# A change to a kernel

A Trainium2 kernel in Tile for eight cores. Each change is traced through the code before it is run; then its result is given, and at the end why.

## The inputs

From the reference program:

~~~python
D_MODEL = 1024
BATCH = 1
SEQ = 512
DEPTH = 1
CTX_LEN = 256
GRID_W = 64
W_R = 1280
H_R = 5
BW = W_R // H_R
LRU_C = 8.0
CONV_R = 4
CONV_R_LEFT = 2
W_G = 1024
H_G = 8
GC = W_G // H_G
CHUNK = 128
D_FF = 2816
N_MOD = 6
EPS = 1e-6
OFF_RX = 0
OFF_RG = OFF_RX + W_R
OFF_U = OFF_RG + W_R
OFF_V = OFF_U + W_G
OFF_GR = OFF_V + W_G
OFF_GG = OFF_GR + D_MODEL
N_IN = OFF_GG + D_MODEL
kernel_name = "hybrid_rglru_gmlp_convffn_diffusion_block"
_first_inputs = setup_float32
_narrow_inputs = setup_float32
~~~

The reference program's inputs, by name, type and shape, before any split over the cores:

~~~text
x: bfloat16 [1, 512, 1024]
c: bfloat16 [1, 1024]
ctx: bfloat16 [1, 256, 1024]
c_ctx: bfloat16 [1024]
w_mod: bfloat16 [1, 1024, 6144]
b_mod: bfloat16 [1, 6144]
g_norm1: bfloat16 [1, 1024]
w_in: bfloat16 [1, 1024, 6656]
conv_w: bfloat16 [1, 4, 1280]
conv_b: bfloat16 [1, 1280]
lru_lam: bfloat16 [1, 2, 1280]
lru_wa: bfloat16 [1, 2, 5, 256, 256]
lru_ba: bfloat16 [1, 2, 1280]
lru_wx: bfloat16 [1, 2, 5, 256, 256]
lru_bx: bfloat16 [1, 2, 1280]
g_v: bfloat16 [1, 1024]
w_s: bfloat16 [1, 8, 128, 128]
b_s: bfloat16 [1, 128, 8]
w_pr: bfloat16 [1, 1280, 1024]
w_pg: bfloat16 [1, 1024, 1024]
w_out: bfloat16 [1, 1024, 1024]
g_norm2: bfloat16 [1, 1024]
w_up: bfloat16 [1, 1024, 5632]
ffn_conv_w: bfloat16 [1, 3, 3, 2816]
ffn_conv_b: bfloat16 [1, 2816]
w_down: bfloat16 [1, 2816, 1024]
g_final: bfloat16 [1024]
~~~

## The kernel

This version passes the check below.

~~~python
from concourse import mybir
import concourse.bass as bass
from concourse.libnrt import PhysicalAddress, get_dma_mask_from_physical, logical_to_physical_core_id
from concourse.masks import make_identity
BF = mybir.dt.bfloat16
F32 = mybir.dt.float32
AF = mybir.ActivationFunctionType
OP = mybir.AluOpType
ET = mybir.EngineType
GROUP = [list(range(8))]
HEAD_SRC = [0, 2, 4, 5, 7]
EPS = 1e-6
NLE = "natural_log_exp_and_others"
UORD = (0, 2, 1, 3)
def input_shard_spec():
    return {}
def kernel(tc, ins, outs):
    nc = tc.nc
    out = outs[0]
    V, S, G, T, SY = nc.vector, nc.scalar, nc.gpsimd, nc.tensor, nc.sync
    def send(dst, src, name, **kw):
        with tc.collective(replica_groups=GROUP, shared_outs=[dst], sems=1) as cc:
            (recv,) = cc.sems
            n = cc.remote_dma_broadcast_einops(dst, src, remote_sem=recv, **kw)
            cc.wait_inc(recv, n, acquire=[dst])
    with (tc.sbuf_pool(name="sb", bufs=1) as sb, tc.psum_pool(name="ps", bufs=1) as ps,
          tc.manual_schedule(engines={ET.SP, ET.Activation, ET.PE, ET.DVE, ET.Pool})):
        def t(shape, dt, name, tag=None):
            return sb.tile(shape, dt, name=name, tag=tag or name)
        def bank(name):
            return ps.tile([128, 512], F32, name=name, tag="one", bufs=3)
        def bankb(name):
            return ps.tile([128, 1024], BF, name=name, tag="aux", bufs=1)
        def aux(name):
            return ps.tile([128, 512], F32, name=name, tag="aux", bufs=1)
        def big(name):
            return ps.tile([128, 1024], F32, name=name, tag="big", bufs=2)
        crow = t([16, 128], BF, "crow")
        rows = t([56, 128], BF, "rows")
        rows2 = t([17, 128], BF, "rows2")
        ident = t([128, 128], BF, "ident")
        r8 = lambda v: v.rearrange("(k p) -> k p", p=128)
        S.dma_start(out=crow[0:8, :], in_=r8(ins["c"][0]))
        S.dma_start(out=crow[8:16, :], in_=r8(ins["c_ctx"]))
        S.dma_start(out=rows[0:48, :], in_=r8(ins["b_mod"][0]))
        S.dma_start(out=rows[48:56, :], in_=r8(ins["g_norm1"][0]))
        S.preload_act_table_set(NLE)
        def index(eng):
            p = eng.snap(eng.partition_id(), min_val=0, max_val=7)
            h = nc.s_assert_within(eng.snap((p * 5) >> 3), 0, 4, skip_runtime_bounds_check_because="core index is below 8")
            return p, h
        pid, head = index(SY)
        make_identity(nc, ident[:])
        pidg, headg = index(G)
        lrow = t([11, 256], BF, "lrow")
        frow = t([10, 352], BF, "frow")
        bsrow = t([1, 128], BF, "bsrow")
        wsq = t([128, 128], BF, "wsq")
        hs_ = bass.ds(headg * 256, 256)
        G.dma_start(out=lrow[0:4, :], in_=ins["conv_w"][0][:, hs_])
        G.dma_start(out=lrow[4:5, :], in_=ins["conv_b"][0:1, hs_])
        G.dma_start(out=lrow[5:7, :], in_=ins["lru_lam"][0][:, hs_])
        G.dma_start(out=lrow[7:9, :], in_=ins["lru_ba"][0][:, hs_])
        G.dma_start(out=lrow[9:11, :], in_=ins["lru_bx"][0][:, hs_])
        wmA = t([128, 8, 256], BF, "wmA", "W4")
        wmB = t([128, 8, 512], BF, "wmB", "W8")
        xc = t([128, 6, 1024], BF, "xc", "X12")
        xo = t([64, 1024], BF, "xo")
        wr = t([128, 8, 1024], BF, "wr", "W16")
        wa = t([128, 2, 2, 256], BF, "wa")
        wx = t([128, 2, 2, 256], BF, "wx")
        wpr = t([128, 10, 1024], BF, "wpr", "W20")
        wpg = t([128, 8, 1024], BF, "wpg", "P16")
        wmod = ins["w_mod"][0].rearrange("(k p) n -> p k n", p=128)
        win = ins["w_in"][0].rearrange("(k p) n -> p k n", p=128)
        for k in range(0, 8, 4):
            SY.dma_start(out=wmA[:, k:k + 4, :], in_=wmod[:, k:k + 4, bass.ds(pid * 256, 256)])
        for i in range(4):
            SY.dma_start(out=xc[:, 2 + i, :], in_=ins["x"][0][i * 128:(i + 1) * 128, :])
        onesb = t([128, 128], BF, "onesb")
        V.memset(onesb[:], 1.0)
        epst = t([128, 1], F32, "epst")
        V.memset(epst[:], EPS)
        eps4 = t([128, 1], F32, "eps4")
        V.memset(eps4[:], 4 * EPS)
        qt = t([128, 1], F32, "qt")
        V.memset(qt[:], 0.25)
        pxp = [t([128, 776], BF, f"pxp{i}") for i in range(2)]
        for i in range(2):
            V.memset(pxp[i][:], 0.0)
        def warm(n, mov):
            p = bank("warm")
            for j in range(n):
                T.matmul(p[:], onesb[:], mov, start=(j == 0), stop=(j == n - 1))
        warm(4, pxp[0][:, 0:512])
        pc = bankb("pc")
        T.transpose(pc[:, 0:16], crow[:], ident[0:16, 0:16])
        e1 = t([128, 16], F32, "e1")
        S.activation(e1[:], pc[:, 0:16], AF.Exp, scale=-1.0)
        V.tensor_scalar(e1[:], e1[:], 1.0, None, OP.add)
        V.reciprocal(e1[:], e1[:])
        sc = t([128, 2, 8], BF, "sc")
        V.tensor_tensor(sc[:].rearrange("p a b -> p (a b)"), pc[:, 0:16], e1[:], OP.mult)
        def modcol(dst, w, blk, ncol):
            for k in range(8):
                T.matmul(dst, w[:, k, blk * 128:(blk + 1) * 128], sc[:, 0:ncol, k], start=(k == 0), stop=(k == 7))
        warm(4, pxp[0][:, 0:512])
        pm = bank("pm")
        for m in range(2):
            modcol(pm[:, 2 * m:2 * m + 2], wmA, m, 2)
        mA = t([128, 4], F32, "mA")
        V.tensor_copy(mA[:], pm[:, 0:4])
        V.tensor_copy(wr[:, 0, 0:1], mA[:, 0:1])
        gA = t([128, 16, 2], F32, "gA")
        send(gA[:].rearrange("p (r j) c -> p r (j c)", j=2), mA[:], "gA", repeat="R p f -> S p R f")
        prow = bankb("prow")
        T.transpose(prow[:, 0:56], rows[:], ident[0:56, 0:56])
        cols = t([128, 73], F32, "cols")
        lcol = t([128, 2, 12], F32, "lcol")
        warm(16, pxp[0][:, 0:512])
        G.dma_start(out=rows2[0:8, :], in_=r8(ins["g_norm2"][0]))
        G.dma_start(out=rows2[8:16, :], in_=r8(ins["g_final"]))
        G.dma_start(out=rows2[16:17, :], in_=ins["g_v"][0:1, bass.ds(pidg * 128, 128)])
        G.dma_start(out=frow[0:9, :], in_=ins["ffn_conv_w"][0].rearrange("a b c -> (a b) c")[:, bass.ds(pidg * 352, 352)])
        G.dma_start(out=frow[9:10, :], in_=ins["ffn_conv_b"][0:1, bass.ds(pidg * 352, 352)])
        G.dma_start(out=wsq[:], in_=ins["w_s"][0][bass.ds(pidg, 1)].rearrange("o a b -> (o a) b"))
        G.dma_start(out=bsrow[:], in_=ins["b_s"][0][:, bass.ds(pidg, 1)].rearrange("a o -> o a"), allow_slow_non_contiguous=True)
        gpad = [t([128, 10, 66], BF, f"gpad{i}") for i in range(3)]
        for i in range(3):
            G.memset(gpad[i][:], 0.0)
        for k in range(0, 8, 4):
            SY.dma_start(out=wr[:, k:k + 4, 0:256], in_=win[:, k:k + 4, bass.ds(head * 256, 256)])
        for i in range(2):
            SY.dma_start(out=xc[:, i, :], in_=ins["ctx"][0][i * 128:(i + 1) * 128, :])
        for k in range(0, 8, 4):
            SY.dma_start(out=wr[:, k:k + 4, 512:640], in_=win[:, k:k + 4, bass.ds(pid * 128 + 3584, 128)])
        for d in range(2):
            SY.dma_start(out=wa[:, d], in_=ins["lru_wa"][0][d, bass.ds(head, 1)].rearrange("o (k p) j -> p (o k) j", p=128))
            SY.dma_start(out=wx[:, d], in_=ins["lru_wx"][0][d, bass.ds(head, 1)].rearrange("o (k p) j -> p (o k) j", p=128))
        for k in range(0, 8, 4):
            SY.dma_start(out=wr[:, k:k + 4, 640:768], in_=win[:, k:k + 4, bass.ds(pid * 128 + 2560, 128)])
        SY.dma_start(out=xo[:], in_=ins["x"][0][bass.ds(pid * 64, 64), :])
        for k in range(0, 8, 4):
            SY.dma_start(out=wr[:, k:k + 4, 768:1024], in_=win[:, k:k + 4, bass.ds(pid * 256 + 4608, 256)])
        for k in range(0, 8, 4):
            SY.dma_start(out=wr[:, k:k + 4, 256:512], in_=win[:, k:k + 4, bass.ds(head * 256 + 1280, 256)])
        for k in range(0, 8, 2):
            SY.dma_start(out=wmB[:, k:k + 2, :], in_=wmod[:, k:k + 2, bass.ds(pid * 512 + 2048, 512)])
        for k in range(8):
            SY.dma_start(out=wpg[:, k, :], in_=ins["w_pg"][0][k * 128:(k + 1) * 128, :])
        for k in range(10):
            SY.dma_start(out=wpr[:, k, :], in_=ins["w_pr"][0][k * 128:(k + 1) * 128, :])
        ss = t([128, 6], F32, "ss")
        rs1 = t([128, 6], F32, "rs1")
        xs = t([128, 6, 1024], BF, "xs", "X16")
        def square(i, eng):
            if eng is S:
                S.activation(xs[:, i, :], xc[:, i, :], AF.Square, accum_out=ss[:, i:i + 1])
            else:
                V.scalar_tensor_tensor(xs[:, i, :], xc[:, i, :], 1.0, xc[:, i, :], OP.mult, OP.mult, accum_out=ss[:, i:i + 1])
        def rstd(s):
            S.activation(rs1[:, s], ss[:, s], AF.Ln, scale=1.0 / 1024, bias=epst[:])
            S.activation(rs1[:, s], rs1[:, s], AF.Exp, scale=-0.5)
        dg = t([128, 6, 128], BF, "dg")
        def scale(i):
            V.tensor_scalar(dg[:, i, :], ident[:], rs1[:, i:i + 1], None, OP.mult)
        square(2, S)
        square(3, V)
        V.tensor_copy(cols[:, 0:56], prow[:, 0:56])
        square(4, S)
        square(5, V)
        rstd(slice(2, 6))
        for i in range(2, 6):
            scale(i)
        s1 = t([128, 2, 8], F32, "s1")
        V.tensor_tensor(gA[:], gA[:], cols[:, 0:16].unsqueeze(2).to_broadcast([128, 16, 2]), OP.add)
        for c in range(2):
            V.scalar_tensor_tensor(s1[:, c, :], gA[:, 8:16, c], 1.0, cols[:, 48:56], OP.add, OP.mult)
        for i in range(2):
            T.transpose(prow[:, 64 + 12 * i:75 + 12 * i], lrow[:, i * 128:(i + 1) * 128], ident[0:11, 0:11])
        V.tensor_copy(lcol[:, :, 0:11], prow[:, 64:88].rearrange("p (a b) -> p a b", a=2)[:, :, 0:11])
        cdiag = t([128, 8, 128], BF, "cdiag")
        for j in range(4):
            for i in range(2):
                G.tensor_scalar(cdiag[:, 2 * j + i, :], ident[:], lcol[:, i, j:j + 1], None, OP.mult)
        hT = t([128, 8, 768], BF, "hT", "W12")
        ph = [bank(f"phx{k}") for k in range(3)] + [big("phx3"), big("phx5"), aux("phx7")]
        phx = [ph[0][:], ph[1][:], ph[2][:], ph[3][:, 0:512], ph[3][:, 512:1024], ph[4][:, 0:512], ph[4][:, 512:1024], ph[5][:]]
        for k in range(8):
            for i in range(4):
                T.matmul(phx[k][:, i * 128:(i + 1) * 128], xc[:, 2 + i, k * 128:(k + 1) * 128], dg[:, 2 + i, :], start=True, stop=True)
        def evac_x(k):
            dst = hT[:, k, 256:768]
            if k in (0, 2, 5, 7):
                S.activation(dst, phx[k], AF.Identity, scale=s1[:, 0, k:k + 1], bias=gA[:, k, 0:1])
            else:
                V.tensor_scalar(dst, phx[k], s1[:, 0, k:k + 1], gA[:, k, 0:1], OP.mult, OP.add)
        KO = (0, 1, 2, 3, 5, 4, 7, 6)
        for k in KO:
            evac_x(k)
        square(0, S)
        square(1, V)
        rstd(slice(0, 2))
        scale(0)
        scale(1)
        sp = t([128, 2, 2], F32, "sp")
        ab = t([128, 2, 2], F32, "ab")
        S.activation(ab[:], lcol[:, :, 5:7], AF.Abs)
        S.activation(ab[:], ab[:], AF.Exp, scale=-1.0)
        S.activation(ab[:], ab[:], AF.Ln, bias=1.0)
        V.tensor_scalar(sp[:], lcol[:, :, 5:7], -1.0, 0.0, OP.mult, OP.max)
        V.tensor_tensor(sp[:], sp[:], ab[:], OP.add)
        V.tensor_scalar(sp[:], sp[:], -4.0, None, OP.mult)
        hb = t([128, 2, 4], F32, "hb")
        V.tensor_scalar(hb[:], lcol[:, :, 7:11], 0.5, None, OP.mult)
        prx = [bank(f"prx{i}") for i in range(2)]
        for n, k in enumerate(KO):
            for i in range(2):
                T.matmul(prx[i][:], wr[:, k, i * 128:(i + 1) * 128], hT[:, k, 256:768], start=(n == 0), stop=(n == 7))
        phc = [big(f"phc{j}") for j in range(2)]
        for k in range(8):
            for i in range(2):
                T.matmul(phc[k // 4][:, k % 4 * 256 + i * 128:k % 4 * 256 + i * 128 + 128], xc[:, i, k * 128:(k + 1) * 128], dg[:, i, :], start=True, stop=True)
        S.copy(pxp[0][:, 261:773], prx[0][:])
        V.tensor_copy(pxp[1][:, 261:773], prx[1][:])
        for k in (0, 4, 1, 5, 2, 6, 3, 7):
            dst, src = hT[:, k, 0:256], phc[k // 4][:, k % 4 * 256:k % 4 * 256 + 256]
            if k < 4:
                S.activation(dst, src, AF.Identity, scale=s1[:, 1, k:k + 1], bias=gA[:, k, 1:2])
            else:
                V.tensor_scalar(dst, src, s1[:, 1, k:k + 1], gA[:, k, 1:2], OP.mult, OP.add)
        xr = [t([128, 1024], BF, f"xr{i}") for i in range(2)]
        pcx = []
        for i in range(2):
            p = bank(f"pcx{i}")
            for j in range(4):
                T.matmul(p[:], cdiag[:, 2 * j + i, :], pxp[i][:, 259 + j:771 + j], start=(j == 0), stop=(j == 3))
            pcx.append(p)
        prc = [big(f"prc{i}") for i in range(2)]
        for i in range(2):
            for k in range(8):
                T.matmul(prc[i][:, 0:256], wr[:, k, i * 128:(i + 1) * 128], hT[:, k, 0:256], start=(k == 0), stop=(k == 7))
        S.activation(xr[0][:, 256:768], pcx[0][:], AF.Identity, bias=lcol[:, 0, 4:5])
        V.tensor_scalar(xr[1][:, 256:768], pcx[1][:], lcol[:, 1, 4:5], None, OP.add)
        pv = bank("pv")
        def vmm(n):
            for k in range(8):
                T.matmul(pv[:, n * 128:(n + 1) * 128], hT[:, k, 256 + n * 128:384 + n * 128], wr[:, k, 512:640], start=(k == 0), stop=(k == 7))
        S.copy(pxp[0][:, 2:258], prc[0][:, 0:256])
        V.tensor_copy(pxp[1][:, 2:258], prc[1][:, 0:256])
        S.preload_act_table_set("exp_and_others")
        pcc = [big(f"pcc{i}") for i in range(2)]
        for i in range(2):
            for j in range(4):
                T.matmul(pcc[i][:, 0:256], cdiag[:, 2 * j + i, :], pxp[i][:, j:j + 256], start=(j == 0), stop=(j == 3))
        for i in range(2):
            V.tensor_scalar(xr[i][:, 0:256], pcc[i][:, 0:256], lcol[:, i, 4:5], None, OP.add)
        for i in range(2):
            V.tensor_copy(xr[i][:, 768:1024], xr[i][:, 0:256])
        vq = t([128, 512], F32, "vq", "yl")
        vt = t([128, 512], F32, "vt", "rgel")
        vg = t([128, 4, 128], BF, "vg")
        vgf = vg[:].rearrange("p a b -> p (a b)")
        def vgelu2():
            V.scalar_tensor_tensor(vgf, vt[:], 1.0, pv[:], OP.add, OP.mult)
        vss = t([128, 4], F32, "vss")
        vsq = t([128, 4, 128], BF, "vsq", "sq")
        vssg = t([128, 8, 4], F32, "vssg")
        aall = t([128, 4, 768], F32, "aall", "A12")
        gi, a2, a2p = {}, {}, {}
        fcol = t([128, 3, 10], F32, "fcol")
        fdiag = t([128, 9, 128], BF, "fdiag")
        gfd = t([128, 8, 128], BF, "gfd")
        def xmm(p, o):
            for k in range(8):
                T.matmul(p, wr[:, k, o:o + 128], hT[:, k, 256:768], start=(k == 0), stop=(k == 7))
        mt = {}
        def gates_pe(u):
            d, i = u // 2, u % 2
            pp = {}
            for nm, w in (("r", wa), ("i", wx)):
                pp[nm] = p = big("pg" + nm)
                for (o, a, n) in (((512, 256, 512),) if d == 0 else ((0, 256, 512),)):
                    for k in range(2):
                        T.matmul(p[:, o:o + n], w[:, d, k, i * 128:(i + 1) * 128], xr[k][:, a:a + n], start=(k == 0), stop=(k == 1))
            for nm, w in (("r", wa), ("i", wx)):
                for (o, a, n) in (((256, 0, 256),) if d == 0 else ((512, 768, 256),)):
                    for k in range(2):
                        T.matmul(pp[nm][:, o:o + n], w[:, d, k, i * 128:(i + 1) * 128], xr[k][:, a:a + n], start=(k == 0), stop=(k == 1))
            return pp
        def gates(u, pp):
            d, i = u // 2, u % 2
            full = lambda p: p[:, 256:1024] if d == 0 else p[:, 0:768]
            S.activation(aall[:, u, :], full(pp["r"]), AF.Tanh, scale=0.5, bias=hb[:, i, d:d + 1])
            gi[u] = t([128, 768], BF, f"gi{u}")
            S.activation(gi[u][:], full(pp["i"]), AF.Tanh, scale=0.5, bias=hb[:, i, 2 + d:3 + d])
            if u == 1:
                S.activation(vq[:], pv[:], AF.Square, scale=0.044715 ** 0.5)
                V.scalar_tensor_tensor(vt[:], vq[:], 1.0, pv[:], OP.add, OP.mult)
            x0 = 0 if d == 0 else 256
            V.scalar_tensor_tensor(gi[u][:], gi[u][:], 1.0, xr[i][:, x0:x0 + 768], OP.add, OP.mult)
            S.activation(aall[:, u, :], aall[:, u, :], AF.Exp, scale=sp[:, i, d:d + 1], bias=sp[:, i, d:d + 1])
            if u == 1:
                V.tensor_copy(mB[:], pm2[:, 0:4])
                V.tensor_copy(bsb[:], pm2[:, 128:256])
                S.activation(vt[:], vt[:], AF.Tanh, scale=0.7978845608028654)
                vgelu2()
            if d == 0:
                a2p[i] = t([128, 2, 768], F32, f"a2p{i}", ("a2p", "W8")[i])
            a2[u] = a2p[i][:, d, :]
            V.tensor_tensor(a2[u], aall[:, u, :], aall[:, u, :], OP.mult)
        def root(u):
            mt[u] = t([128, 768], BF, f"m{u}", f"m{UORD.index(u)}")
            S.activation(mt[u][:], a2[u], AF.Sqrt, scale=-0.25, bias=qt[:])
        def scan(u, M):
            if M:
                M.tensor_tensor(gi[u][:], gi[u][:], mt[u][:], OP.mult)
            hs[u] = t([128, 768], BF, f"hs{u}")
            if u < 2:
                V.tensor_tensor_scan(hs[u][:], aall[:, u, :], gi[u][:], 0.0, OP.mult, OP.add)
            else:
                V.tensor_tensor_scan(hs[u][:, ::-1], aall[:, u, ::-1], gi[u][:, ::-1], 0.0, OP.mult, OP.add)
        def y_add(i, E):
            E.tensor_tensor(yl[:, i, :], hs[i][:, 256:768], hs[2 + i][:, 0:512], OP.add)
        def y_mul(i, E):
            E.tensor_tensor(sB[:, i].rearrange("p s f -> p (s f)"), yl[:, i, :], rgel[:, i, :], OP.mult)
        hs = {}
        sA = t([128, 8, 3, 64], BF, "sA")
        sB = t([128, 2, 8, 64], BF, "sB")
        ug = t([128, 512], BF, "ug")
        yg = t([128, 4, 128], BF, "yg")
        s2 = t([128, 8], F32, "s2")
        m2h = t([128, 8], F32, "m2h")
        vr = t([128, 4], F32, "vr")
        pp0 = gates_pe(0)
        pf = bankb("pf")
        for i in range(3):
            n = 128 if i < 2 else 96
            T.transpose(pf[0:n, i * 10:i * 10 + 10], frow[:, i * 128:i * 128 + n], ident[0:10, 0:10])
        T.transpose(pf[:, 128:256], wsq[:], ident[:])
        T.transpose(pf[:, 256:273], rows2[:], ident[0:17, 0:17])
        for k in range(8):
            T.transpose(pf[:, 512 + k * 64:576 + k * 64], xo[:, k * 128:(k + 1) * 128], ident[0:64, 0:64])
        for i in range(3):
            n = 128 if i < 2 else 96
            V.tensor_copy(fcol[0:n, i, :], pf[0:n, i * 10:i * 10 + 10])
        V.tensor_copy(cols[:, 56:73], pf[:, 256:273])
        wsT = t([128, 128], BF, "wsT")
        V.tensor_copy(wsT[:], pf[:, 128:256])
        x1 = t([128, 8, 64], F32, "x1")
        V.tensor_copy(x1[:].rearrange("p a b -> p (a b)"), pf[:, 512:1024])
        gates(0, pp0)
        gates(2, gates_pe(2))
        vmm(0)
        vmm(1)
        pp1 = gates_pe(1)
        vmm(2)
        vmm(3)
        pm2 = aux("pm2")
        for m in range(4):
            modcol(pm2[:, m:m + 1], wmB, m, 1)
        T.matmul(pm2[:, 128:256], onesb[0:1, :], bsrow[:], start=True, stop=True)
        mB = t([128, 4], F32, "mB")
        bsb = t([128, 128], BF, "bsb")
        gB = t([128, 32], F32, "gB")
        with tc.collective(replica_groups=GROUP, shared_outs=[gB[:], vssg[:]], sems=2) as cc:
            gates(1, pp1)
            n0 = cc.remote_dma_broadcast_einops(gB[:].rearrange("p (r j) -> p r j", j=4), mB[:], remote_sem=cc.sems[0], repeat="R p f -> S p R f")
            cc.wait_inc(cc.sems[0], n0, acquire=[gB[:]])
            G.tensor_tensor(vsq[:], vg[:], vg[:], OP.mult)
            pp3 = gates_pe(3)
            S.preload_act_table(AF.Sqrt)
            for u in (0, 2, 1):
                root(u)
            scan(0, V)
            G.tensor_tensor(gi[2][:], gi[2][:], mt[2][:], OP.mult)
            V.tensor_reduce(vss[:], vsq[:], mybir.AxisListType.X, OP.add)
            n1 = cc.remote_dma_broadcast_einops(vssg[:], vss[:], remote_sem=cc.sems[1], repeat="R p f -> S p R f")
            cc.wait_inc(cc.sems[1], n1, acquire=[vssg[:]])
        G.tensor_tensor(gB[:], gB[:], cols[:, 16:48], OP.add)
        shb = t([128, 8], BF, "shb")
        G.tensor_copy(shb[:], gB[:, 8:16])
        scan(2, None)
        S.preload_act_table_set("exp_and_others")
        gates(3, pp3)
        scan(1, G)
        G.tensor_tensor(vssg[:, 0:4, :], vssg[:, 0:4, :], vssg[:, 4:8, :], OP.add)
        G.tensor_tensor(vssg[:, 0:2, :], vssg[:, 0:2, :], vssg[:, 2:4, :], OP.add)
        G.tensor_tensor(vr[:], vssg[:, 0, :], vssg[:, 1, :], OP.add)
        pu = bank("pu")
        xmm(pu[:], 640)
        pgt = [bank(f"pgate{j}") for j in range(2)]
        xmm(pgt[0][:], 768)
        xmm(pgt[1][:], 896)
        prg = big("prg")
        for i in range(2):
            xmm(prg[:, i * 512:(i + 1) * 512], 256 + 128 * i)
        S.preload_act_table(AF.Sqrt)
        root(3)
        S.activation(vr[:], vr[:], AF.Sqrt, scale=1.0 / 1024, bias=eps4[:])
        V.reciprocal(vr[:], vr[:])
        S.preload_act_table(AF.Gelu_apprx_tanh)
        rgel = t([128, 2, 512], BF, "rgel2", "rgel")
        yl = t([128, 2, 512], BF, "yl2", "yl")
        for i in range(2):
            S.activation(rgel[:, i, :], prg[:, i * 512:(i + 1) * 512], AF.Gelu_apprx_tanh)
        S.activation(ug[:], pu[:], AF.Gelu_apprx_tanh)
        rB = t([128, 2, 8, 64], BF, "rB", "xr0")
        rA = t([128, 8, 3, 64], BF, "rA", "W4")
        with tc.collective(replica_groups=GROUP, shared_outs=[rB[:], rA[:]], sems=3) as cc:
            y_add(0, G)
            G.tensor_tensor(vg[:], vg[:], vr[:].unsqueeze(2).to_broadcast([128, 4, 128]), OP.mult)
            wout = t([128, 8, 1024], BF, "wout", "X16")
            wup = t([128, 8, 2, 352], BF, "wup", "X12")
            wu = ins["w_up"][0].rearrange("(k p) (g n) -> p k g n", p=128, g=2)
            for k in range(0, 8, 2):
                for g in range(2):
                    SY.dma_start(out=wup[:, k:k + 2, g, :], in_=wu[:, k:k + 2, g, bass.ds(pid * 352, 352)])
            for k in range(8):
                SY.dma_start(out=wout[:, k, :], in_=ins["w_out"][0][k * 128:(k + 1) * 128, :])
            wshr = t([128, 2, 352], BF, "wshr", "pxp0")
            pws = big("pws")
            for g in range(2):
                if g == 1:
                    psx = aux("psx")
                    for n in range(4):
                        T.matmul(psx[:, n * 128:(n + 1) * 128], vg[:, n, :], wsT[:], start=True, stop=True)
                for k in range(8):
                    T.matmul(pws[:, g * 512:g * 512 + 352], shb[:, k:k + 1].to_broadcast([128, 128]), wup[:, k, g, :], start=(k == 0), stop=(k == 7))
            for j in range(2):
                S.activation(sA[:, :, j, :], pgt[j][:].rearrange("p (s f) -> p s f", s=8), AF.Tanh, scale=0.5)
            S.preload_act_table_set(NLE)
            scan(3, V)
            y_mul(0, V)
            y_add(1, V)
            y_mul(1, V)
            V.scalar_tensor_tensor(yg[:], psx[:].rearrange("p (a b) -> p a b", a=4), cols[:, 72:73], bsb[:].unsqueeze(1).to_broadcast([128, 4, 128]), OP.mult, OP.add)
            V.tensor_tensor(sA[:, :, 2, :], yg[:].rearrange("p a (s f) -> p (a s) f", f=64), ug[:].rearrange("p (s f) -> p s f", s=8), OP.mult)
            for i in range(2):
                n = cc.remote_dma_broadcast_einops(rB[:, i], sB[:, i], remote_sem=cc.sems[i], rearrange="R p S f -> S p R f")
                cc.wait_inc(cc.sems[i], n, acquire=[rB[:, i]])
            n = cc.remote_dma_broadcast_einops(rA[:], sA[:], remote_sem=cc.sems[2], rearrange="R p S a f -> S p R a f")
            cc.wait_inc(cc.sems[2], n, acquire=[rA[:]])
        S.activation(wshr[:], pws[:].rearrange("p (g f) -> p g f", g=2)[:, :, 0:352], AF.Identity, scale=1.0 / 128)
        for j in range(8):
            S.activation(gfd[:, j, :], ident[:], AF.Identity, scale=cols[:, 64 + j:65 + j])
        for j in range(9):
            G.tensor_scalar(fdiag[:, j, :], ident[:], fcol[:, 0, j:j + 1], None, OP.mult)
        wd0 = t([128, 8, 1024], BF, "wd0", "W16")
        wd1 = t([128, 6, 1024], BF, "wd1", "W12")
        wd2 = t([128, 6, 1024], BF, "wd2", "A12")
        wd3 = t([128, 4, 1024], BF, "wd3", "W8")
        wdt = {}
        for r in range(8):
            wdt[0, r] = wd0[:, r, :]
            wdt[1, r] = wd1[:, r, :] if r < 6 else wd3[:, r - 6, :]
            wdt[2, r] = wd2[:, r, :] if r < 6 else wd3[:, r - 4, :]
        def loaddown(i, rs=range(8)):
            n = 128 if i < 2 else 96
            for r in rs:
                SY.dma_start(out=wdt[i, r][0:n, :], in_=ins["w_down"][0][r * 352 + i * 128:r * 352 + i * 128 + n, :])
        def hold(w, src):
            V.tensor_copy(w[0:96, :, 0:1], src.unsqueeze(1).to_broadcast([96, w.shape[1], 1]))
        b3 = lambda p: p[:].rearrange("p (a b) -> p a b", a=8)
        hold(wd0[:, 0:6, :], rB[0:96, 1, 0, 0:1])
        loaddown(0, range(6))
        V.scalar_tensor_tensor(s2[:], gB[:, 16:24], 1.0, cols[:, 56:64], OP.add, OP.mult)
        V.tensor_scalar(m2h[:], gB[:, 0:8], 0.5, None, OP.mult)
        ms2 = t([128, 8], F32, "ms2")
        V.tensor_tensor(ms2[:], m2h[:], s2[:], OP.mult)
        x1s = t([128, 8, 64], F32, "x1s", "W8")
        V.tensor_tensor(x1s[:], x1[:], s2[:].unsqueeze(2).to_broadcast([128, 8, 64]), OP.mult)
        mg = t([128, 8, 64], F32, "mg")
        g4 = lambda a: a.rearrange("p (r j) f -> p r j f", j=2)
        mr = t([128, 8, 64], F32, "mr", "cdiag")
        mm = t([128, 8, 64], BF, "mm")
        ppr = bank("ppr")
        for i in range(2):
            for b in range(8):
                for k in range(i, 10, 2):
                    T.matmul(ppr[:, b * 64:(b + 1) * 64], wpr[:, k, b * 128:(b + 1) * 128], rB[:, i, HEAD_SRC[k // 2], :], start=(b == 0 and k == 0), stop=(b == 7 and k == 9))
        V.scalar_tensor_tensor(g4(mr[:]), rA[:, 0:4, 0:2, :], 1.0, g4(b3(ppr)), OP.add, OP.mult)
        for h in range(2):
            ppg = bank("ppg")
            for b in range(4):
                bb = 4 * h + b
                for r in range(8):
                    T.matmul(ppg[:, b * 64:(b + 1) * 64], wpg[:, r, bb * 128:(bb + 1) * 128], rA[:, r, 2, :], start=(r == 0), stop=(r == 7))
            hh = slice(4 * h, 4 * h + 4)
            V.scalar_tensor_tensor(g4(mg[:, hh, :]), rA[:, 4 + 2 * h:6 + 2 * h, 0:2, :], 1.0, ppg[:, 0:256].rearrange("p (r j f) -> p r j f", r=2, j=2), OP.add, OP.mult)
            V.tensor_tensor(mm[:, hh, :], mg[:, hh, :], mr[:, hh, :], OP.add)
        sq = t([128, 8, 64], BF, "sq2", "sq")
        pss = aux("pss")
        h2o = t([128, 8, 64], BF, "h2o")
        w20 = t([128, 20, 512], BF, "w20", "W20")
        h2 = [w20[:, 0:2, :].rearrange("p a b -> p (a b)").rearrange("p (r k f) -> p r k f", r=8, k=2)]
        h2 += [t([128, 8, 2, 64], BF, f"h2{q}", ("", "h2b", "rgel", "sB")[q])[:] for q in range(1, 4)]
        Lo = t([128, 64], F32, "Lo")
        Lr = t([128, 8, 64], F32, "Lr", "a2p")
        N3 = (128, 128, 96)
        pfg = [bank(f"pfg{i}") for i in range(3)]
        def upmm(p, g, i, ks):
            n = N3[i]
            for k in ks:
                T.matmul(p[0:n, :], wup[:, k, g, i * 128:i * 128 + n], h2[k // 2][:, :, k % 2, :], start=(k == 0), stop=False)
        def upend(p, g, i):
            n = N3[i]
            T.matmul(p[0:n, :], wshr[:, g, i * 128:i * 128 + n], std[:], start=False, stop=True)
        v3 = lambda a: a.rearrange("p (a b) -> p a b", a=8)
        def gate_in(i):
            n = N3[i]
            V.tensor_tensor(gpad[i][0:n, 1:9, 1:65], v3(pfg[i][0:n, :]), v3(r2b[0:n, :]), OP.mult)
        rC = [t([128, 8, 64], BF, f"rC{i}") for i in range(3)]
        def gel(i, src):
            n = N3[i]
            gl = t([128, 512], BF, f"gl{i}", f"m{i}")
            S.activation(gl[0:n, :], src, AF.Gelu_apprx_tanh, bias=fcol[0:n, i, 9:10])
            return gl
        def conv(i, d, nt):
            n = N3[i]
            p = big(f"pfc{i}")
            for j in range(nt):
                a, b = j // 3, j % 3
                T.matmul(p[0:n, 0:512], fdiag[0:n, d + j, 0:n], gpad[i][0:n, a:a + 8, b:b + 64], start=(j == 0), stop=(j == nt - 1))
            return p
        def gelacc(i):
            return gel(i, tp(i, 0))
        def tp(i, j):
            return w20[0:N3[i], 2 + 9 * (i - 1) + j, :] if i else t0[:, j - 6, :]
        t0 = t([128, 3, 512], BF, "t0")
        def prod(i, js, E):
            n = N3[i]
            for j in js:
                a, b = j // 3, j % 3
                src, w = gpad[i][0:n, a:a + 8, b:b + 64], fcol[0:n, i, j:j + 1]
                if E is S:
                    S.activation(v3(tp(i, j)), src, AF.Identity, scale=w)
                else:
                    E.tensor_scalar(v3(tp(i, j)), src, w, None, OP.mult)
        def add(i, *pairs, E=V):
            for a, b in pairs:
                E.tensor_tensor(tp(i, a), tp(i, a), tp(i, b), OP.add)
        def up(i):
            p = bank("pfu")
            upmm(p, 1, i, range(8))
            upend(p, 1, i)
            return p
        def norm(i, gl, E):
            n = N3[i]
            E.tensor_tensor(gl[0:n, :], gl[0:n, :], r2h[0:n, :], OP.mult)
        po = [big(f"po{h}") for h in range(2)]
        with tc.collective(replica_groups=GROUP, shared_outs=[h2[q] for q in range(4)] + [Lr[:]], sems=5) as cc:
            for h, kk in ((0, range(4)), (1, range(4)), (0, range(4, 8)), (1, range(4, 8))):
                for b in range(4):
                    bb = 4 * h + b
                    for k in kk:
                        T.matmul(po[h][:, b * 64:(b + 1) * 64], wout[:, k, bb * 128:(bb + 1) * 128], mm[:, k, :], start=(b == 0 and k == 0), stop=(b == 3 and k == 7))
            for q in range(4):
                for k in (2 * q, 2 * q + 1):
                    V.scalar_tensor_tensor(h2o[:, k, :], po[q // 2][:, k % 4 * 64:k % 4 * 64 + 64], ms2[:, k:k + 1], x1s[:, k, :], OP.mult, OP.add)
                n = cc.remote_dma_broadcast_einops(h2[q].rearrange("p r k f -> p r (k f)"), h2o[:, 2 * q:2 * q + 2, :].rearrange("p k f -> p (k f)"),
                                                   remote_sem=cc.sems[q], repeat="R p f -> S p R f")
                cc.wait_inc(cc.sems[q], n, acquire=[h2[q]])
            for h in range(2):
                hh = slice(4 * h, 4 * h + 4)
                for b in range(4):
                    bb = 4 * h + b
                    V.scalar_tensor_tensor(x1[:, bb, :], po[h][:, b * 64:(b + 1) * 64], m2h[:, bb:bb + 1], x1[:, bb, :], OP.mult, OP.add)
                S.activation(sq[:, hh, :], x1[:, hh, :], AF.Square)
            warm(6, mm[:].rearrange("p a b -> p (a b)"))
            for i in (1, 0):
                upmm(pfg[i], 0, i, range(2))
            for k in range(8):
                T.matmul(pss[:, 0:64], onesb[:], sq[:, k, :], start=(k == 0), stop=(k == 7))
            S.activation(Lo[:], pss[:, 0:64], AF.Ln, scale=1.0 / 1024, bias=epst[:])
            n = cc.remote_dma_broadcast_einops(Lr[:], Lo[:], remote_sem=cc.sems[4], repeat="R p f -> S p R f")
            cc.wait_inc(cc.sems[4], n, acquire=[Lr[:]])
        ya = t([64, 2, 8, 512], BF, "ya", "P16")
        G.memset(ya[:], 0.0)
        std = t([128, 512], BF, "std", "pxp1")
        r2b = t([128, 512], F32, "r2b", "xr1")
        lrf = Lr[:].rearrange("p a b -> p (a b)")
        S.activation(std[:], lrf, AF.Exp, scale=0.5)
        S.activation(r2b[:], lrf, AF.Exp, scale=-0.5)
        S.preload_act_table(AF.Gelu_apprx_tanh)
        r2h = t([128, 512], BF, "r2h")
        S.copy(r2h[:], r2b[:])
        for w in (wd0[:, 6:8, :], wd1, wd3[:, 0:2, :]):
            hold(w, Lr[0:96, 0, 0:1])
        loaddown(0, range(6, 8))
        loaddown(1)
        upmm(pfg[2], 0, 2, range(2))
        for q in (1, 2):
            for i in (1, 0, 2):
                upmm(pfg[i], 0, i, range(2 * q, 2 * q + 2))
        for i in (1, 0, 2):
            upmm(pfg[i], 0, i, range(6, 8))
            upend(pfg[i], 0, i)
            gate_in(i)
        with tc.collective(replica_groups=GROUP, shared_outs=[rC[i][0:N3[i]] for i in range(3)], sems=3) as cc:
            def exchange(i, gl, pu_):
                n = N3[i]
                a = t([128, 8, 64], BF, f"act{i}")
                V.tensor_tensor(a[0:n].rearrange("p s f -> p (s f)"), pu_[0:n, :], gl[0:n, :], OP.mult)
                m = cc.remote_dma_broadcast_einops(rC[i][0:n], a[0:n], remote_sem=cc.sems[i], rearrange="R p S f -> S p R f")
                cc.wait_inc(cc.sems[i], m, acquire=[rC[i][0:n]])
                for w in ((wd2[:, 0:5, :],), (wd2[:, 5:6, :], wd3[:, 2:4, :]), ())[i]:
                    hold(w, a[0:96, 0, 0:1])
                if i < 2:
                    loaddown(2, range(5 * i, 5 + 3 * i))
            prod(1, range(6), S)
            prod(1, (7, 8), G)
            add(1, (7, 8), E=G)
            prod(0, (6, 7, 8), V)
            add(0, (7, 8), (6, 7))
            p0 = conv(0, 0, 6)
            V.tensor_tensor(tp(0, 6), tp(0, 6), p0[:, 0:512], OP.add)
            g0 = gel(0, tp(0, 6))
            norm(0, g0, G)
            u0 = up(0)
            u1 = up(1)
            prod(2, (0, 1, 2), S)
            prod(1, (6,), V)
            add(1, (0, 1), (2, 3), (0, 2), (4, 5), (0, 4), (0, 6))
            exchange(0, g0, u0)
            add(1, (0, 7))
            g1 = gelacc(1)
            norm(1, g1, G)
            prod(2, (3, 4, 5), S)
            prod(2, (6, 7, 8), V)
            add(2, (7, 8), (6, 7), (0, 1))
            exchange(1, g1, u1)
            add(2, (2, 6), (3, 4), (0, 2), (3, 5), (0, 3))
            g2 = gelacc(2)
            norm(2, g2, V)
            u2 = up(2)
            exchange(2, g2, u2)
        S.preload_act_table_set(NLE)
        zp = [aux("za"), bank("zb"), bank("zc")]
        zc = {b: ((0, b) if b < 4 else (1 + (b - 4) // 2, b % 2)) for b in range(8)}
        for i in range(3):
            n = N3[i]
            for b in range(8):
                p, o = zc[b]
                for r in range(8):
                    T.matmul(zp[p][:, o * 64:(o + 1) * 64], wdt[i, r][0:n, b * 128:(b + 1) * 128], rC[i][0:n, r, :],
                             start=(i == 0 and o == 0 and r == 0), stop=(i == 2 and b in (3, 5, 7) and r == 7))
        x2 = t([128, 8, 64], BF, "x2")
        sq2 = t([128, 8, 64], BF, "sq3", "sq")
        pt = [big(f"pt{h}") for h in range(2)]
        zt = t([128, 6, 64], F32, "zt", "mg")
        V.tensor_tensor(zt[:, 0:4, :], zp[0][:, 0:256].rearrange("p (a b) -> p a b", a=4), gB[:, 24:28].unsqueeze(2).to_broadcast([128, 4, 64]), OP.mult)
        V.tensor_tensor(x2[:, 0:4, :], zt[:, 0:4, :], x1[:, 0:4, :], OP.add)
        for k in (4, 5):
            S.activation(zt[:, k, :], zp[1][:, (k - 4) * 64:(k - 3) * 64], AF.Identity, scale=gB[:, 24 + k:25 + k])
        for k in (6, 7):
            V.scalar_tensor_tensor(x2[:, k, :], zp[2][:, (k - 6) * 64:(k - 5) * 64], gB[:, 24 + k:25 + k], x1[:, k, :], OP.mult, OP.add)
        V.tensor_tensor(x2[:, 4:6, :], zt[:, 4:6, :], x1[:, 4:6, :], OP.add)
        for c in (slice(0, 4), slice(6, 8), slice(4, 6)):
            S.activation(sq2[:, c, :], x2[:, c, :], AF.Square)
        ps3 = bank("ps3")
        def tr(k):
            T.matmul(pt[k // 4][0:64, k % 4 * 128:k % 4 * 128 + 128], x2[:, k, :], gfd[:, k, :], start=True, stop=True)
        def ssq(k):
            T.matmul(ps3[0:64, 0:1], sq2[:, k, :], onesb[:, 0:1], start=(k == 0), stop=(k == 5))
        for k in (0, 1, 2, 3, 6, 7):
            tr(k)
        for k in (0, 1, 2, 3):
            ssq(k)
        for k in (4, 5):
            tr(k)
        for k in (6, 7, 4, 5):
            ssq(k)
        r3 = t([64, 1], F32, "r3")
        S.activation(r3[:], ps3[0:64, 0:1], AF.Ln, scale=1.0 / 1024, bias=epst[0:64, :])
        S.activation(r3[:], r3[:], AF.Exp, scale=-0.5)
        yo = t([64, 1024], BF, "yo", "yl")
        ov = out[0].rearrange("(r t) (h d) -> t h r d", t=64, h=2)
        S.activation(yo[:, 0:512], pt[0][0:64, 0:512], AF.Identity, scale=r3[:])
        V.tensor_scalar(yo[:, 512:1024], pt[1][0:64, 0:512], r3[:], None, OP.mult)
        with tc.collective(replica_groups=GROUP, shared_outs=[ya[:]], sems=2) as cc:
            for arm in tc.SwitchCoreId([ET.Pool]):
                rank = arm.logical % 8
                me = arm.pa.phys
                phys = [logical_to_physical_core_id(arm.logical - rank + r, arm.node_id_4) for r in range(8)]
                to = PhysicalAddress.from_phys(phys[0], node_id=arm.node_id_4)
                if rank:
                    for h in range(2):
                        cc.remote_dma(ya[:, h, rank, :], yo[:, h * 512:(h + 1) * 512], remote_sem=cc.sems[h],
                                      pid=to.pnc, routing_id=to.rid, dma_engine_mask=get_dma_mask_from_physical(me, phys[0]))
                else:
                    cc.wait_entry_barrier(synchronizes=[ya[:]])
                    n = sum(get_dma_mask_from_physical(p, phys[0]).bit_count() for p in phys[1:])
                    for h in range(2):
                        cc.wait_inc(cc.sems[h], n, acquire=[ya[:, h]])
        for h in range(2):
            S.dma_start(out=ov[:, h, 0, :], in_=yo[:, h * 512:(h + 1) * 512])
        for h in range(2):
            SY.dma_start(out=ov[:, h, 1:8, :], in_=ya[:, h, 1:8, :])
~~~

## The check

Each version is built for the chip and then run in the instruction-level simulator with its race detector on. The run must end, and the outputs must be finite and agree with the reference within bounds. A version can fail by a data race, a semaphore race, a deadlock, NaN or inf, wrong values, a read of memory that it has not written, or a refusal by the build. The simulator fills memory that was never written with NaN and refuses most reads of bytes that still belong to an earlier tile. Tile gives a tile its slot at its first write; tiles of one tag take their slots in the order in which the code first writes them, while other ready work may be reordered; a deadlock over slots is found when the kernel is built.

## Change 1, to the kernel above

~~~diff
--- before.py
+++ after.py
@@ -183,6 +183,8 @@
         for j in range(4):
             for i in range(2):
                 G.tensor_scalar(cdiag[:, 2 * j + i, :], ident[:], lcol[:, i, j:j + 1], None, OP.mult)
+        ya = t([64, 2, 8, 512], BF, "ya")
+        G.memset(ya[:], 0.0)
         hT = t([128, 8, 768], BF, "hT", "W12")
         ph = [bank(f"phx{k}") for k in range(3)] + [big("phx3"), big("phx5"), aux("phx7")]
         phx = [ph[0][:], ph[1][:], ph[2][:], ph[3][:, 0:512], ph[3][:, 512:1024], ph[4][:, 0:512], ph[4][:, 512:1024], ph[5][:]]
@@ -575,8 +577,6 @@
             S.activation(Lo[:], pss[:, 0:64], AF.Ln, scale=1.0 / 1024, bias=epst[:])
             n = cc.remote_dma_broadcast_einops(Lr[:], Lo[:], remote_sem=cc.sems[4], repeat="R p f -> S p R f")
             cc.wait_inc(cc.sems[4], n, acquire=[Lr[:]])
-        ya = t([64, 2, 8, 512], BF, "ya", "P16")
-        G.memset(ya[:], 0.0)
         std = t([128, 512], BF, "std", "pxp1")
         r2b = t([128, 512], F32, "r2b", "xr1")
         lrf = Lr[:].rearrange("p a b -> p (a b)")
~~~

### Trace

1. The diff, hunk by hunk.
- Hunk 1 adds `ya = t([64, 2, 8, 512], BF, "ya")` and `G.memset(ya[:], 0.0)` after the `cdiag` loop. `t` uses `tag or name`, so the tag is a new one, `ya`.
- Hunk 2 removes the later tile of the same shape under tag `P16` and its memset, which stood after the `Lr` collective. `P16` keeps `wpg` only. No PSUM bank, semaphore or index changes.

2. Operands of the moved memset. `ya` is 64 partitions of bf16 in SBUF and Pool writes it, with no PSUM involved. Its compute neighbours on Pool are the eight `cdiag` `tensor_scalar` calls before and `vsq` after, none of which touches `ya`. The instruction is legal where it stands.

3. Is every byte of `ya` written before it is read? The memset covers all of it; `cc.remote_dma(ya[:, h, rank, :], ...)` later fills ranks 1 to 7, and `SY.dma_start(out=ov[:, h, 1:8, :], in_=ya[:, h, 1:8, :])` reads only those. The name is bound well before. Closed by the memset and by `cc.wait_inc(cc.sems[h], n, acquire=[ya[:, h]])`.

4. Could a peer's write meet the early memset, or bytes of another tile? The last collective lists `shared_outs=[ya[:]]` and rank 0 runs `cc.wait_entry_barrier(synchronizes=[ya[:]])`, with the memset now far earlier in the code. With its own tag there is no earlier tenant; formerly `wpg` had to be finished by the `ppg` matmuls. Ordering does not get worse.

5. Does the removal take a wait away that others need? The old memset waited for `wpg` to be released. No later tile takes `P16`, so nothing else rested on that release.

6. Space: `ya` takes 2*8*512*2 = 16384 bytes per partition, reserved on all partitions though only 64 are used. Previously it cost nothing, since `wpg` is 8*1024*2 = 16384 in the same slot. The pool has `bufs=1`, so the total is one slot per tag at its largest tile. Tiny tiles are padded to 32 bytes.

7. Large tags: W4 4096, W8 8192, X12 12288, W16 16384, W20 20480, P16 16384, X16 16384, W12 12288, A12 12288. Sum 118784.

8. Middle tags.
- `gi0-3`, `hs0-3`, `m0-3` at 1536 each: 18432; `a2p` 6144. Running 143360.
- `xo`, `wa`, `wx`, `cdiag`, `xr0`, `xr1`, `yl`, `rgel`, `gfd`, `sB`, `x1`, `mg`, `h2b`: 13*2048 = 26624. Running 169984.
- `sA`, `t0`, three `rC`, three `act`: 4*3072 = 12288. Running 182272.
- `vg`, `sq`, `ug`, `yg`, `mm`, `h2o`, `r2h`, `x2`: 8192. Running 190464.
- `gpad` 3*1344 = 4032, `pxp0` and `pxp1` 3136, `fdiag` 2304, `dg` 1536: 11008. Running 201472.

9. Small tags.
- `crow`, `rows`, `rows2`, `ident`, `bsrow`, `wsq`, `onesb`, `wsT`, `bsb`, `Lo`: 2560.
- `lrow` 512, `frow` 704: 1216.
- `cols` 320, `gA`, `vssg`, `fcol`, `gB` 512, `lcol` 96, `e1` and `s1` 128: 1056.
- Eighteen tiles of 32 (`epst`, `eps4`, `qt`, `sc`, `mA`, `ss`, `rs1`, `sp`, `ab`, `hb`, `vss`, `s2`, `m2h`, `vr`, `mB`, `shb`, `ms2`, `r3`): 576.
The running total is 206880 bytes before the change.

10. The limit: the Trainium skill's SBUF page gives 224 KiB active per partition and about 208 KiB usable, 212992 bytes, once the 16 KiB descriptor scratch is reserved. The kernel issues `G.dma_start`, so that scratch is in use. The earlier version leaves 6112 bytes. With `ya` the total is 206880 + 16384 = 223264, over by 10272.

11. Could another slot absorb it? Tags do not lend slots to each other, and `P16` is still held by `wpg`. Only if the scratch were not reserved (limit 229376) would the sum fit, by 6112 bytes. The Pool-issued loads speak against that.

12. Weighing: data flow and barriers close in steps 3 to 5. The space sum does not close, and it is met at allocation, before any instruction runs. The forecast is a build refusal for lack of SBUF; the remaining doubt is the exact budget.

Verdict before the run: the build refuses it (chance of passing: 9 in 100).

### Result

The version was refused by the build.

~~~text
ValueError: Not enough space for pool "sb" with 218.03125 kb per partition, max_allocated=0 in MemoryType.SB. There was 207.8740234375 kb per partition left
Pool allocated at kernel.py:33
~~~

## Trying a fix

Step 10 found it: the message's 218.03125 kb is its 223264 bytes, and 207.8740234375 kb left is 212863, so 10401 are missing. The new tag `ya` overfills pool "sb". Retagging `xs`, `wout` and `wd0` onto slots already dead drops one 16384-byte tag.

~~~diff
--- before.py
+++ after.py
@@ -153,5 +153,5 @@
         ss = t([128, 6], F32, "ss")
         rs1 = t([128, 6], F32, "rs1")
-        xs = t([128, 6, 1024], BF, "xs", "X16")
+        xs = t([128, 6, 1024], BF, "xs", "A12")
         def square(i, eng):
             if eng is S:
@@ -413,5 +413,5 @@
             y_add(0, G)
             G.tensor_tensor(vg[:], vg[:], vr[:].unsqueeze(2).to_broadcast([128, 4, 128]), OP.mult)
-            wout = t([128, 8, 1024], BF, "wout", "X16")
+            wout = t([128, 8, 1024], BF, "wout", "W16")
             wup = t([128, 8, 2, 352], BF, "wup", "X12")
             wu = ins["w_up"][0].rearrange("(k p) (g n) -> p k g n", p=128, g=2)
@@ -449,5 +449,5 @@
         for j in range(9):
             G.tensor_scalar(fdiag[:, j, :], ident[:], fcol[:, 0, j:j + 1], None, OP.mult)
-        wd0 = t([128, 8, 1024], BF, "wd0", "W16")
+        wd0 = t([128, 8, 1024], BF, "wd0", "P16")
         wd1 = t([128, 6, 1024], BF, "wd1", "W12")
         wd2 = t([128, 6, 1024], BF, "wd2", "A12")
@@ -465,6 +465,4 @@
             V.tensor_copy(w[0:96, :, 0:1], src.unsqueeze(1).to_broadcast([96, w.shape[1], 1]))
         b3 = lambda p: p[:].rearrange("p (a b) -> p a b", a=8)
-        hold(wd0[:, 0:6, :], rB[0:96, 1, 0, 0:1])
-        loaddown(0, range(6))
         V.scalar_tensor_tensor(s2[:], gB[:, 16:24], 1.0, cols[:, 56:64], OP.add, OP.mult)
         V.tensor_scalar(m2h[:], gB[:, 0:8], 0.5, None, OP.mult)
@@ -492,4 +490,6 @@
             V.scalar_tensor_tensor(g4(mg[:, hh, :]), rA[:, 4 + 2 * h:6 + 2 * h, 0:2, :], 1.0, ppg[:, 0:256].rearrange("p (r j f) -> p r j f", r=2, j=2), OP.add, OP.mult)
             V.tensor_tensor(mm[:, hh, :], mg[:, hh, :], mr[:, hh, :], OP.add)
+        hold(wd0[:, 0:6, :], rB[0:96, 1, 0, 0:1])
+        loaddown(0, range(6))
         sq = t([128, 8, 64], BF, "sq2", "sq")
         pss = aux("pss")
~~~

Tag X16 vanishes, so the pool needs 206880 bytes, under 212863. In code order `xs` ends before `aall` starts, `wr` before `wout`, and `wpg` before `wd0` once its hold and load follow the `ppg` loop. The early `ya` memset stays. The new risk is a queue or slot wait formed by the three new handovers; none of them waits on work behind it, so a pass is likely. Chance of passing: 88 in 100.

The patched version passed the check.

The pass confirms that the retagged pool builds and that its order and values hold; the patched version was not run on a chip. The patch cures the fault and keeps the early `ya` memset. It gives up overlap: `wout` now waits for the last reads of `wr`, and the first six `wd0` loads follow the `ppg` reads of `wpg`. Loading `wout` into `P16` after the `ppg` loop is another, untested, place. No retag was tested alone. The words "onto slots already dead" do not fit `xs`: it is the first tile in `A12`, ahead of `aall`. They fit `wd0` only because its first hold and load were moved after the `ppg` loop.

## Why change 1 failed

The pool is opened with `bufs=1`: tiles of one tag share a slot and each tag costs its largest tile, so a new tag adds its whole size. The rule comes from the tag arithmetic in the code and the limit in the message. Before the change, `ya` followed `wpg` in `P16`, a slot of exactly its size, and added nothing.

On a chip. The build refuses this version, so no program exists and nothing reaches a chip.

On a chip. The build refuses this version, so no program exists and nothing reaches a chip.

The trace in hindsight. The forecast was right, by the true cause. Steps 6 to 10 decided it, and the totals 206880 and 223264 recount exactly.

Step 10 is false in its limit: "about 208 KiB usable, 212992 bytes" was 212863 in this build. Hence "leaves 6112 bytes" should be 5983, and "over by 10272" should be 10401.

The message closes the doubt of steps 11 and 12 about the exact budget: nearly the full scratch-reduced size was left, not 229376. Step 11 is right that `P16` is held by `wpg`, but room could be made by regrouping other tiles: the patched version ends `X16` and passes with `ya` on its own tag.

To carry over. When a tile without a `bufs=` of its own, in an SBUF pool with `bufs=1`, moves from a shared tag to a tag of its own, add its full per-partition size to the sum of all the pool's tags, take off whatever the old tag shrinks by if the tile was its largest, and compare with what is left for the pool (here 212863 bytes, slightly under what remains after the DMA scratch). A nearly full pool here had under 6 KiB for a 16 KiB tile. To make room, look for tiles whose uses end before others begin, and regroup the tags.
